# A change to a kernel

A Trainium2 kernel in Tile. Each change is traced through the code before it is run; then its result is given, and at the end why.

## The inputs

From the reference program:

~~~python
D_MODEL = 1024
BATCH = 1
SEQ = 1024
DEPTH = 1
EPS = 1e-6
D_FF = 2816
MLA_HEADS = 8
MLA_Q_RANK = 384
MLA_KV_RANK = 256
MLA_NOPE = 64
MLA_ROPE = 32
MLA_V = 64
MLA_THETA = 10000.0
MLA_WIDTH = MLA_HEADS * MLA_V
DIL_HEADS = 8
DIL_HEAD_DIM = 64
DIL_PATTERNS = ((128, 1), (512, 4), (2048, 16))
DIL_WIDTH = DIL_HEADS * DIL_HEAD_DIM
ROPE_THETA = 500000.0
ROPE_DIM = DIL_HEAD_DIM // 4
N_BRANCH = 2
Q_BLOCK = 128
NEG = -1e30
IN_SPLITS = (MLA_Q_RANK, MLA_KV_RANK, MLA_ROPE, DIL_WIDTH, DIL_WIDTH, DIL_WIDTH, N_BRANCH * D_MODEL)
IN_DIM = int(sum(IN_SPLITS))
kernel_name = 'hybrid_mla_dilated_macaron_block'
_drawn_inputs = setup_inputs
def setup_inputs(seed: int = 0) -> dict:
    key = jax.random.key(seed)
    ks = iter(jax.random.split(key, 32))
    def w(shape, fan_in):
        return jax.random.normal(next(ks), (DEPTH,) + shape, jnp.float32) * (fan_in ** -0.5)
    def gain(n):
        return 1.0 + 0.05 * jax.random.normal(next(ks), (DEPTH, n), jnp.float32)
    x = jax.random.normal(next(ks), (BATCH, SEQ, D_MODEL), jnp.float32)
    offset = jax.random.randint(next(ks), (BATCH, 1), 0, 4096, dtype=jnp.int32)
    positions = (offset + jnp.arange(SEQ, dtype=jnp.int32)[None, :]).astype(jnp.int32)
    return {
        'x': x,
        'positions': positions,
        'ffn1_pre_g': gain(D_MODEL),
        'ffn1_post_g': gain(D_MODEL),
        'ffn1_w_gate': w((D_MODEL, D_FF), D_MODEL),
        'ffn1_w_up': w((D_MODEL, D_FF), D_MODEL),
        'ffn1_w_down': w((D_FF, D_MODEL), D_FF),
        'mix_pre_g': gain(D_MODEL),
        'w_in': w((D_MODEL, IN_DIM), D_MODEL),
        'b_gate': 0.1 * jax.random.normal(next(ks), (DEPTH, N_BRANCH * D_MODEL), jnp.float32),
        'q_norm_g': gain(MLA_Q_RANK),
        'w_uq': w((MLA_Q_RANK, MLA_HEADS * (MLA_NOPE + MLA_ROPE)), MLA_Q_RANK),
        'kv_norm_g': gain(MLA_KV_RANK),
        'w_uk': w((MLA_KV_RANK, MLA_HEADS * MLA_NOPE), MLA_KV_RANK),
        'w_uv': w((MLA_KV_RANK, MLA_HEADS * MLA_V), MLA_KV_RANK),
        'w_branch_a': w((MLA_WIDTH, D_MODEL), MLA_WIDTH),
        'w_branch_b': w((DIL_WIDTH, D_MODEL), DIL_WIDTH),
        'w_out': w((D_MODEL, D_MODEL), D_MODEL),
        'mix_post_g': gain(D_MODEL),
        'ffn2_pre_g': gain(D_MODEL),
        'ffn2_post_g': gain(D_MODEL),
        'ffn2_w_gate': w((D_MODEL, D_FF), D_MODEL),
        'ffn2_w_up': w((D_MODEL, D_FF), D_MODEL),
        'ffn2_w_down': w((D_FF, D_MODEL), D_FF),
    }
def setup_inputs(seed=0):
    import zlib
    import numpy as np
    out = dict(_drawn_inputs(seed))
    spreads = {}
    factors = {'q_norm_g': 2.949, 'ffn2_post_g': 3.734}
    for name, (base, spread) in spreads.items():
        noise = np.random.default_rng([zlib.crc32(name.encode()), seed]).standard_normal(out[name].shape)
        drawn = base * np.exp(spread * noise) if base else spread * noise
        out[name] = __import__('jax').numpy.asarray(drawn.astype(out[name].dtype))
    for name, factor in factors.items():
        out[name] = (out[name] * factor).astype(out[name].dtype)
    return out
~~~

## The kernel

This version passes the check below. Parts that the changes do not touch are left out, as marked.

~~~python
import heapq
import math
import numpy as np
import concourse.bass as bass
import concourse.tile as tile
from concourse import mybir
F32 = mybir.dt.float32
F32R = mybir.dt.float32r
I32 = mybir.dt.int32
AF = mybir.ActivationFunctionType
ALU = mybir.AluOpType
AX = mybir.AxisListType
S = 1024
D = 1024
DFF = 2816
P = 128
NT = S // P
NK = D // P
EPS = 1e-6
NEG = -1e30
MAGIC = 12582912.0
C_ID = 0
C_B1 = C_ID + 128
C_B23 = C_B1 + 3 * 256
C_SEL = C_B23 + 2 * 256
C_SELT = C_SEL + 4 * 128
C_MJ = C_SELT + 4 * 128
C_INV = C_MJ + 4
C_END = C_INV + 24
def _parts(v, n, bits=12):
    r = []
    for _ in range(n - 1):
        e = math.floor(math.log2(abs(v))) - (bits - 1)
        q = math.trunc(v / 2.0**e) * 2.0**e
        r.append(q)
        v -= q
    r.append(v)
    return r
# ... lines 39 to 43 left out
    def cut(v, n):
        r = []
        for _ in range(n):
            f = float(v)
            if f == 0.0:
                r.append(0.0)
                continue
            e = math.floor(math.log2(abs(f))) - 11
            q = math.trunc(f / 2.0**e) * 2.0**e
            r.append(q)
            v -= decimal.Decimal(q)
        return r
    def residue(n):
        v = decimal.Decimal(n)
        return v - two_pi * (v / two_pi).to_integral_value()
# ... lines 59 to 84 left out
GATES_FROM = 5
class Event:
    def __init__(self, n=1):
        self.left, self.waiting = n, []
class Tokens:
    def __init__(self, n):
        self.free, self.waiting = n, []
class Plan:
    LAG = 0.2
    def __init__(self):
        self.now, self.seq = 0.0, 0
        self.heap, self.busy, self.queue = [], {}, {}
        self.alive = set()
    def _at(self, t, fn):
        self.seq += 1
        heapq.heappush(self.heap, (t, self.seq, fn))
    def spawn(self, gen, rank=5):
        self.alive.add(gen)
        self._at(self.now, lambda: self._step(gen, rank))
    def set(self, ev):
        ev.left -= 1
        if ev.left == 0:
            for fn in ev.waiting:
                self._at(self.now, fn)
            ev.waiting = []
    def release(self, tok, n=1):
        tok.free += n
        while tok.free > 0 and tok.waiting:
            tok.free -= 1
            self._at(self.now, heapq.heappop(tok.waiting)[2])
    def _step(self, gen, rank):
        while True:
            try:
                w = next(gen)
            except StopIteration:
                self.alive.discard(gen)
                return
            go = lambda: self._step(gen, rank)
            if isinstance(w, Event):
                if w.left <= 0:
                    continue
                w.waiting.append(go)
            elif isinstance(w, Tokens):
                if w.free > 0:
                    w.free -= 1
                    continue
                self.seq += 1
                heapq.heappush(w.waiting, (rank, self.seq, go))
            elif isinstance(w, tuple):
                self.seq += 1
                heapq.heappush(self.queue.setdefault(w[0], []), (rank, self.seq, w, go))
                self._serve(w[0])
            else:
                self._at(self.now + w, go)
            return
    def _serve(self, eng):
        q = self.queue.get(eng)
        if not q or self.busy.get(eng, 0.0) > self.now:
            return
        _, _, (_, dur, write), go = heapq.heappop(q)
        write()
        end = self.now + dur
        self.busy[eng] = end
        self._at(end, lambda: self._serve(eng))
        self._at(end + (2.0 if eng == "dma" else self.LAG), go)
    def run(self):
        while self.heap:
            self.now, _, fn = heapq.heappop(self.heap)
            fn()
        stuck = [(g.__name__, g.gi_frame.f_lineno) for g in self.alive]
        assert not stuck, f"processes wait for ever: {stuck}"
def build(tc, a, consts, out, dbg=None):
    from contextlib import ExitStack
    with ExitStack() as es:
        _build(tc, es, a, consts, out, dbg)
def _build(tc, es, a, consts, out, dbg):
    nc = tc.nc
    sb = es.enter_context(tc.tile_pool(name="sb", bufs=1))
    pp = es.enter_context(tc.tile_pool(name="pp", bufs=1, space=bass.MemoryType.PSUM))
    dr = es.enter_context(tc.tile_pool(name="dr", bufs=1, space=bass.MemoryType.DRAM))
    V, A, G, T = nc.vector, nc.scalar, nc.gpsimd, nc.tensor
# ... lines 166 to 168 left out
    NU = 30
    cnt = [0]
    def nm(s):
        cnt[0] += 1
        return f"{s}_{cnt[0]}"
    def slot(shape, dt=F32, name="u"):
        return sb.tile(shape, dt, tag="u", bufs=NU, name=nm(name))
    def half_slot(shape, dt=F32, name="t"):
        return sb.tile(shape, dt, tag="t", bufs=4, name=nm(name))
    def small(shape, dt=F32, name="m", bufs=4):
        return sb.tile(shape, dt, tag=f"m_{name}", bufs=bufs, name=nm(name))
    def two_banks():
        return pp.tile([P, 2, 512], F32, tag="s", bufs=2, name=nm("s"))
    def bank():
        return pp.tile([P, 512], F32, tag="b", bufs=4, name=nm("b"))
    def keep(shape, dt=F32, name="c"):
        return sb.tile(shape, dt, tag=name, name=name)
    S2 = Tokens(2)
    B1 = Tokens(4)
    def pe(cols, fn):
        return ("pe", cols / 2400.0, fn)
    def act(n, fn):
        return ("act", 0.1 + n * 0.00085, fn)
    def dve(n, fn):
        return ("dve", 0.07 + n * 0.00105, fn)
    def dve2(n, fn):
        return ("dve", 0.07 + n * 0.00058, fn)
    def pool(n, fn):
        return ("pool", 0.15 + n * 0.0021, fn)
    def dma(kb, fn):
        return ("dma", kb / 350.0, fn)
    def mm(o, terms):
        n = len(terms)
        for i, (l, r) in enumerate(terms):
            T.matmul(o, l, r, start=(i == 0), stop=(i == n - 1))
    def three(ah, al, bh, bl):
        return [(ah, bh), (ah, bl), (al, bh)]
# ... lines 206 to 209 left out
    V.memset(neg_half, -0.5)
    def rstd_steps(ssq, n, box):
        def write():
            v = small([P, 1], name="var")
            G.tensor_scalar(v, ssq, 1.0 / n, EPS, op0=ALU.mult, op1=ALU.add)
            r = small([P, 1], name="rstd")
            G.tensor_tensor(r, v, neg_half, op=ALU.pow)
            box.append(r)
        yield ("pool", 0.85, write)
    def row_bcast(src, n, name):
        t = slot([P, n], name=name)
        load(t, src[0:1, :].broadcast_to([P, n]))
        return t
    class XT:
        def __init__(self):
            self.h, self.l = [None, None], [None, None]
            self.ready = [Event() for _ in range(NT)]
        def half(self, hf):
            if self.h[hf] is None:
                self.h[hf] = sb.tile([P, NK, 512], F32R, tag="xh", bufs=2, name=nm("xh"))
                self.l[hf] = sb.tile([P, NK, 512], F32R, tag="xl", bufs=2, name=nm("xl"))
            return self.h[hf], self.l[hf]
    def transpose_split(src, hi, lo, n=4, rows=P):
        yield B1
        box = []
        def tr():
            b = bank()
            for i in range(n):
                T.transpose(b[:rows, i * P : (i + 1) * P], src(i), ident)
            box.append(b[:rows, : n * P].rearrange("p (n c) -> p n c", c=P))
        yield pe(n * 256, tr)
        yield act(n * P, lambda: A.copy(hi, box[0]))
        yield dve(n * P, lambda: V.tensor_sub(lo, box[0], hi))
        plan.release(B1)
    def prenorm(src, g, X, t, rank):
        bx, rs = [], []
        def sq():
            xn = slot([P, D], name="xn")
            ssq = small([P, 1], name="ssq")
            A.activation(xn, src, AF.Square, accum_out=ssq)
            bx.extend((xn, ssq))
        yield act(D + 100, sq)
        yield from rstd_steps(bx[1], D, rs)
        xn = bx[0]
        yield dve(D, lambda: V.scalar_tensor_tensor(xn, src, rs[0], g(), op0=ALU.mult, op1=ALU.mult))
        hf, j = divmod(t, 4)
        xh, xl = X.half(hf)
        done = Event(2)
        def part(kb):
            yield from transpose_split(
                lambda i: xn[:, (4 * kb + i) * P : (4 * kb + i + 1) * P],
                xh[:, 4 * kb : 4 * kb + 4, j * P : (j + 1) * P],
                xl[:, 4 * kb : 4 * kb + 4, j * P : (j + 1) * P],
            )
            plan.set(done)
        for kb in range(2):
            spawn(part(kb), rank)
        yield done
        plan.set(X.ready[t])
    def postnorm(y, g, res_src, dst, t, box):
        bx, rs = [], []
        def ld():
            res = slot([P, D], name="res")
            load(res, res_src[t * P : (t + 1) * P, :])
            box.append(res)
        yield dma(512, ld)
        res = box[0]
        def sq():
            junk = slot([P, D], name="junk")
            ssq = small([P, 1], name="ssq")
            A.activation(junk, y, AF.Square, accum_out=ssq)
            bx.append(ssq)
        yield act(D + 100, sq)
        yield from rstd_steps(bx[0], D, rs)
        yield dve(D, lambda: V.scalar_tensor_tensor(y, y, rs[0], g(), op0=ALU.mult, op1=ALU.mult))
        yield dve(D, lambda: V.tensor_add(res, res, y))
        spawn(iter([dma(512, lambda: load(dst[t * P : (t + 1) * P, :], res))]), 3)
    def raw_tile(w, r0, nk, c0, n):
        t = slot([P, nk, n], name="raw")
        load(t, w[r0 : r0 + nk * P, c0 : c0 + n].rearrange("(k p) c -> p k c", p=P))
        return t
    def split(src, hi, lo, n):
        yield act(n, lambda: A.copy(hi, src))
        yield pool(n, lambda: G.tensor_sub(lo, src, hi))
    class Box:
        pass
    def run_now(fn):
        fn()
        return
        yield
    NB = DFF // 256
    def ffn(X, wg, wu, wd, post, started=None):
        raw_tok, wd_raw_tok = Tokens(4), Tokens(1)
        w_tok, wd_tok, hid_tok = Tokens(3), Tokens(2), Tokens(3)
        ws = {(b, c, m): (Box(), Event()) for b in range(NB) for c in range(2) for m in range(2)}
        wds = {(b, c): (Box(), Event()) for b in range(NB) for c in range(2)}
        hid = {(b, c): (Box(), [Event(), Event()]) for b in range(NB) for c in range(2)}
        acc = [None] * NT
        last_done = Event()
        def prep_gu():
            yield 2.0
            for b in range(NB):
                raws = []
                got = Event(4)
                def one(m, kh):
                    yield raw_tok
                    bx = []
                    yield dma(512, lambda: bx.append(raw_tile((wg, wu)[m], 512 * kh, 4, 256 * b, 256)))
                    raws.append((m, kh, bx[0]))
                    plan.set(got)
                for m in range(2):
                    for kh in range(2):
                        yield from one(m, kh)
                rm = {(m, kh): r for m, kh, r in raws}
                for c in range(2):
                    for m in range(2):
                        yield w_tok
                        bx, ev = ws[b, c, m]
                        wh = slot([P, NK, P], F32R, "wh")
                        wl = slot([P, NK, P], F32R, "wl")
                        bx.w = (wh, wl)
                        for kh in range(2):
                            ks = slice(4 * kh, 4 * kh + 4)
                            yield from split(rm[m, kh][:, :, c * P : (c + 1) * P], wh[:, ks, :], wl[:, ks, :], 512)
                        plan.set(ev)
                plan.release(raw_tok, 4)
        def prep_d():
            for b in range(NB):
                for c in range(2):
                    yield wd_raw_tok
# ... lines 340 to 343 left out
                    def ld():
                        r = slot([P, D], name="rawd")
                        load(r, wd[(2 * b + c) * P : (2 * b + c + 1) * P, :])
                        rb.append(r)
                    yield dma(512, ld)
                    yield wd_tok
                    bx.h, bx.l = slot([P, D], F32R, "wdh"), slot([P, D], F32R, "wdl")
                    yield from split(rb[0], bx.h, bx.l, D)
# ... lines 352 to 357 left out
            bx = Box()
            def silu():
                bx.sg = half_slot([P, 512], name="sg")
                A.activation(bx.sg, ps[:, 0, :], AF.Silu)
            yield act(512, silu)
            def mul():
                V.tensor_mul(bx.sg, ps[:, 1, :], bx.sg)
            yield dve(512, mul)
            plan.release(S2)
            yield act(512, lambda: A.copy(hb.h[:, cs], bx.sg))
            yield dve(512, lambda: V.tensor_sub(hb.l[:, cs], bx.sg, hb.h[:, cs]))
            plan.set(ev[hf])
        def gu():
            for b in range(NB):
                order = [(c, hf) for c in range(2) for hf in range(2)]
                if b == NB - 1:
                    plan.release(w_tok)
                    order = [(c, hf) for hf in range(2) for c in range(2)]
                for c, hf in order:
                    hb = hid[b, c][0]
                    for t in range(4 * hf, 4 * hf + 4):
                        yield X.ready[t]
                    if not hasattr(hb, "h"):
                        yield hid_tok
                        hb.h, hb.l = slot([P, S], F32R, "hh"), slot([P, S], F32R, "hl")
                    yield S2
                    bs = Box()
                    for m in range(2):
                        wb, ev = ws[b, c, m]
                        yield ev
                        def write():
                            if m == 0:
                                bs.ps = two_banks()
                            wh, wl = wb.w
                            terms = []
                            for k in range(NK):
                                terms += three(wh[:, k, :], wl[:, k, :], X.h[hf][:, k, :], X.l[hf][:, k, :])
                            mm(bs.ps[:, m, :], terms)
                        yield pe(24 * 512, write)
                        if hf == 1:
                            plan.release(w_tok)
                    spawn(epi(b, c, hf, bs), 2)
        def evac(b, t, n, ps, ev):
            ns = slice(512 * n, 512 * n + 512)
            if b == 0:
                if acc[t] is None:
                    acc[t] = slot([P, D], name="acc")
                yield act(512, lambda: A.copy(acc[t][:, ns], ps))
            else:
                yield dve(512, lambda: V.tensor_add(acc[t][:, ns], acc[t][:, ns], ps))
            plan.release(B1)
            plan.set(ev)
        def finish(t, ev):
            yield ev
            yield from post(acc[t], t)
        def down():
            yield rot_ready
            for b in range(NB):
                for c in range(2):
                    yield wds[b, c][1]
                for t in range(NT):
                    if t % 4 == 0:
                        for c in range(2):
                            yield hid[b, c][1][t // 4]
                    if t == 4 and b == NB - 1 and started is not None:
                        plan.set(started)
                    ev = Event(2)
                    ts = slice(t * P, (t + 1) * P)
                    for n in range(2):
                        ns = slice(512 * n, 512 * n + 512)
                        yield B1
                        bs = Box()
                        def write():
                            bs.ps = bank()
                            terms = []
                            for c in range(2):
                                hb, wb = hid[b, c][0], wds[b, c][0]
                                terms += three(hb.h[:, ts], hb.l[:, ts], wb.h[:, ns], wb.l[:, ns])
                            mm(bs.ps, terms)
                        yield pe(6 * 512, write)
                        spawn(evac(b, t, n, bs.ps, ev), 1)
                    if b == NB - 1:
                        spawn(finish(t, ev), 3)
                plan.release(hid_tok, 2)
                plan.release(wd_tok, 2)
            plan.set(last_done)
        spawn(prep_gu(), 4)
# ... lines 445 to 448 left out
    h1 = dr.tile([S, D], F32, name="h1")
    h2 = dr.tile([S, D], F32, name="h2")
    qn_d = dr.tile([S, 768], F32, name="qn_d")
    kv_d = dr.tile([S, 1024], F32, name="kv_d")
    dq_d = dr.tile([S, 512], F32, name="dq_d")
    dk_d = dr.tile([S, 512], F32, name="dk_d")
    dv_d = dr.tile([S, 512], F32, name="dv_d")
    lg_d = dr.tile([2 * D, S], F32, name="lg_d")
    oa_d = dr.tile([512, S], F32, name="oa_d")
    ob_d = dr.tile([512, S], F32, name="ob_d")
    w_in = a["w_in"]
    X1, Xm, X2 = XT(), XT(), XT()
    gb = {}
    def gain(key, src, n, factor=None):
        def fetch():
            t = slot([P, n], name=key)
            load(t, src[0:1, :].broadcast_to([P, n]))
            gb[key] = t
        yield dma(512, fetch)
        if factor is not None:
            yield dve2(n, lambda: V.tensor_scalar(gb[key], gb[key], factor, None, op0=ALU.mult))
    def begin():
        def one(t):
            bx = []
            def ld():
                xt = slot([P, D], name="x")
                load(xt, a["x"][t * P : (t + 1) * P, :])
                bx.append(xt)
            yield dma(512, ld)
            yield from prenorm(bx[0], lambda: gb["g1"], X1, t, 3)
        spawn(one(0), 0)
        yield 0.01
        spawn(gain("g1", a["ffn1_pre_g"], D), 0)
        for t in range(1, 4):
            spawn(one(t), 1)
        yield 6.0
        for t in range(4, NT):
            spawn(one(t), 5)
    spawn(begin(), 0)
    tail1 = Event()
    norm_tok = Tokens(2)
    def post1(y, t):
        if t == 0:
            yield from gain("p1", a["ffn1_post_g"], D, 0.5)
            yield from gain("gm", a["mix_pre_g"], D)
        yield norm_tok
        bx = []
        yield from postnorm(y, lambda: gb["p1"], a["x"], h1, t, bx)
        yield from prenorm(bx[0], lambda: gb["gm"], Xm, t, 3)
        plan.release(norm_tok)
    mj = cst[:, P : P + 4]
    inv = cst[:, P + 4 : P + 28]
    shp = [P, NT, 24]
    ct = keep(shp, F32, "ct")
    st = keep(shp, F32, "st")
    nst = keep(shp, F32, "nst")
    rot_ready = Event()
    def tables():
        yield X1.ready[NT - 1]
        def fetch():
            load(cst[:, P:], consts[:, C_MJ:C_END])
            posi = keep([P, NT], I32, "posi")
            load(posi, a["positions"][0:1, :].rearrange("o (t p) -> p (o t)", p=P))
            bx.posi = posi
        bx = Box()
        yield dma(20, fetch)
        posf = keep([P, NT], F32, "posf")
        ang, k, dg, pr, pr2 = (slot(shp, name="rt") for _ in range(5))
        ops = []
        op = ops.append
        op(lambda: V.tensor_copy(posf, bx.posi))
        op(lambda: V.tensor_tensor(ang, posf[:, :, None].broadcast_to(shp), inv[:, None, :].broadcast_to(shp), op=ALU.mult))
        def wrap(v):
            op(lambda: V.tensor_scalar(k, v, 1.0 / (2.0 * math.pi), MAGIC, op0=ALU.mult, op1=ALU.add))
            op(lambda: V.tensor_scalar(k, k, MAGIC, None, op0=ALU.subtract))
            for q in TWO_PI:
                op(lambda q=q: V.scalar_tensor_tensor(v, k, -q, v, op0=ALU.mult, op1=ALU.add))
        for e, w, r in ((20, W20, pr), (8, W8, pr2)):
            big = 1.5 * 2.0 ** (23 + e)
            op(lambda big=big: V.tensor_scalar(dg, ang, big, None, op0=ALU.add))
            op(lambda big=big: V.tensor_scalar(dg, dg, big, None, op0=ALU.subtract))
            op(lambda: V.tensor_sub(ang, ang, dg))
            op(lambda e=e: V.tensor_scalar(dg, dg, 2.0**-e, None, op0=ALU.mult))
            op(lambda r=r, w=w: V.tensor_scalar(r, dg, w[0], None, op0=ALU.mult))
            wrap(r)
            op(lambda r=r, w=w: V.scalar_tensor_tensor(r, dg, w[1], r, op0=ALU.mult, op1=ALU.add))
            op(lambda r=r, w=w: V.scalar_tensor_tensor(r, dg, w[2], r, op0=ALU.mult, op1=ALU.add))
        op(lambda: V.tensor_add(pr, pr, pr2))
        wrap(ang)
        op(lambda: V.tensor_add(ang, ang, pr))
        wrap(ang)
        for dst, shift in ((st, 0.0), (ct, math.pi / 2)):
            if shift:
                op(lambda: V.tensor_scalar(ang, ang, shift, None, op0=ALU.add))
                wrap(ang)
            op(lambda: V.tensor_scalar(k, ang, 3.1415925, -3.1415925, op0=ALU.min, op1=ALU.max))
            op(lambda dst=dst: A.activation(dst, k, AF.Sin))
        op(lambda: V.tensor_scalar(nst, st, -1.0, None, op0=ALU.mult))
        for fn in ops:
            yield dve(192, fn)
        plan.set(rot_ready)
    spawn(tables(), 4)
    ffn1_done = ffn(X1, a["ffn1_w_gate"], a["ffn1_w_up"], a["ffn1_w_down"], post1, tail1)
    def rope(x, t, o, f):
        hh = x.shape[1]
        cs = ct[:, t, o : o + f]
        sn, ns = st[:, t, o : o + f], nst[:, t, o : o + f]
        bc = [P, hh, f]
        def write():
            u = small([P, hh, 2, f], name="ru", bufs=2)
            w = small([P, hh, 2, f], name="rw", bufs=2)
            G.tensor_tensor(u, x, cs[:, None, None, :].broadcast_to([P, hh, 2, f]), op=ALU.mult)
            G.tensor_tensor(w[:, :, 0, :], x[:, :, 1, :], ns[:, None, :].broadcast_to(bc), op=ALU.mult)
            G.tensor_tensor(w[:, :, 1, :], x[:, :, 0, :], sn[:, None, :].broadcast_to(bc), op=ALU.mult)
            G.tensor_tensor(x, u, w, op=ALU.add)
        yield ("pool", 0.6 + hh * f * 6 * 0.0021, write)
    proj_tok = Tokens(2)
    proj_raw = Tokens(2)
    dil_ready = Event(6)
    gate_ready = [Event(4) for _ in range(8)]
# ... lines 569 to 571 left out
    def filler_weights(gi):
        bx = fill[gi]
# ... lines 574 to 578 left out
        for c in range(2):
            yield proj_tok
            if gi < 6:
                wh, wl = slot([P, 4, 256], F32R, "wh"), slot([P, 4, 256], F32R, "wl")
                yield from split(rs[c], wh, wl, 1024)
                plan.release(proj_raw)
            else:
                wh, wl = slot([P, NK, P], F32R, "wh"), slot([P, NK, P], F32R, "wl")
                for kh in range(2):
# ... lines 588 to 593 left out
    def dil_projection(gi, turn, nxt):
        which, part = divmod(gi, 2)
        dst = (dq_d, dk_d, dv_d)[which]
        bx = fill[gi]
        yield turn
        for e in bx.ev:
            yield e
        done = Event(NT)
        def evac(t, ps):
            ob = []
            def cp():
                o = half_slot([P, 256], name="pj")
                if which == 0:
                    A.mul(o, ps[:, :256], 0.125)
                else:
                    A.copy(o, ps[:, :256])
                ob.append(o)
# ... lines 611 to 613 left out
            if which < 2:
                yield rot_ready
                yield from rope(
                    o.rearrange("p (h e) -> p h e", e=64)[:, :, 0:16].rearrange("p h (two f) -> p h two f", two=2),
# ... lines 618 to 620 left out
            plan.set(done)
        for t in range(NT):
            yield Xm.ready[t]
            yield B1
            hf, j = divmod(t, 4)
            js = slice(j * P, (j + 1) * P)
            bs = Box()
            def write():
                bs.ps = bank()
                terms = []
                for k in range(NK):
                    wh, wl = bx.w[k // 4]
                    terms += three(Xm.h[hf][:, k, js], Xm.l[hf][:, k, js], wh[:, k % 4, :], wl[:, k % 4, :])
                mm(bs.ps[:, :256], terms)
            yield pe(24 * 256, write)
# ... lines 636 to 640 left out
    def gate_projection(gi, turn, nxt):
        bx = fill[6 + gi]
        def evac(c, hf, ps):
            ob = []
            def cp():
                o = half_slot([P, 512], name="lg")
                A.copy(o, ps)
                ob.append(o)
            yield act(512, cp)
            plan.release(B1)
            r0 = 256 * gi + P * c
            yield dma(256, lambda: load(lg_d[r0 : r0 + P, 512 * hf : 512 * hf + 512], ob[0]))
            plan.set(gate_ready[gi])
        yield turn
        for c in range(2):
            yield bx.ev[c]
            for hf in range(2):
                yield B1
                bs = Box()
                def write(part):
                    wh, wl = bx.w[c]
                    if part == 0:
                        bs.ps = bank()
                    n = 0
                    k = part
                    for l, r in three(wh[:, k, :], wl[:, k, :], Xm.h[hf][:, k, :], Xm.l[hf][:, k, :]):
                        T.matmul(bs.ps, l, r, start=(part == 0 and n == 0), stop=(part == 7 and n == 2))
                        n += 1
# ... lines 669 to 673 left out
    def filler_prep():
        yield tail1
        for gi in range(14):
            if gi == 1:
                yield latent_on
                plan.release(proj_tok, 2)
            if gi == 6:
                yield gates_on
            yield from filler_weights(gi)
    def fillers():
        turns = [Event() for _ in range(15)]
        plan.set(turns[0])
        for gi in range(14):
            yield turns[gi]
            if gi < 6:
                spawn(dil_projection(gi, turns[gi], turns[gi + 1]), 7)
            else:
                spawn(gate_projection(gi - 6, turns[gi], turns[gi + 1]), 7)
    spawn(filler_prep(), 7)
    latent_on = Event()
    mla_half, gates_on = Event(), Event()
    pd_tok = Tokens(0)
    spawn(fillers(), 7)
    kr = keep([P, NT, 32], F32, "kr")
    cth, ctl = [], []
    ct_ready = [Event(5), Event(5)]
    kv_stored = Event(NT)
    def latent():
        yield ffn1_done
        gq = sb.tile([P, 640], F32, tag="gq", name="gq")
        def lg():
            load(gq[:, 0:384], a["q_norm_g"][0:1, :].broadcast_to([P, 384]))
            load(gq[:, 384:640], a["kv_norm_g"][0:1, :].broadcast_to([P, 256]))
        yield dma(50, lg)
        cn_tok = Tokens(4)
        def compress(c0, n, wn, wide, chunks, c_first):
            ws = []
# ... lines 711 to 719 left out
            for _ in range(chunks):
                cth.append(slot([P, S], F32R, "cth"))
                ctl.append(slot([P, S], F32R, "ctl"))
            cns = [None] * NT
            cn_ready = [Event(4), Event(4)]
            def evac(t, ps):
                bx, rs = Box(), []
                def sq():
                    bx.cn = half_slot([P, n], name="cn")
                    bx.ssq = small([P, 1], name="ssq2")
                    A.activation(bx.cn, ps[:, :n], AF.Square, accum_out=bx.ssq)
                yield act(n + 100, sq)
                if wide > n:
                    yield act(32, lambda: A.copy(kr[:, t, :], ps[:, n:wide]))
                yield from rstd_steps(bx.ssq, n, rs)
                g = gq[:, c0 : c0 + n]
                yield dve(n, lambda: V.scalar_tensor_tensor(bx.cn, ps[:, :n], rs[0], g, op0=ALU.mult, op1=ALU.mult))
# ... lines 737 to 742 left out
            def turn(hf, c, ev):
                yield cn_ready[hf]
                hs = slice(512 * hf, 512 * hf + 512)
                yield from transpose_split(
                    lambda i: cns[4 * hf + i][:, c * P : (c + 1) * P],
                    cth[c_first + c][:, hs].rearrange("p (n c) -> p n c", c=P),
                    ctl[c_first + c][:, hs].rearrange("p (n c) -> p n c", c=P),
                )
                plan.set(ct_ready[hf])
                plan.set(ev)
            def free(ev):
                yield ev
                plan.release(cn_tok, 4)
# ... lines 756 to 763 left out
                    def write():
                        bs.ps = bank()
                        terms = []
                        for k in range(NK):
                            wh, wl = ws[k // wn]
                            terms += three(Xm.h[hf][:, k, js], Xm.l[hf][:, k, js], wh[:, k % wn, :], wl[:, k % wn, :])
                        mm(bs.ps[:, :wide], terms)
# ... lines 771 to 782 left out
            def ld():
                r = slot([P, 768], name="raw")
                load(r, a["w_uq"][c * P : (c + 1) * P, :])
                bx.append(r)
# ... lines 787 to 797 left out
        def evac_q(t, qt, n, ps, ev):
            ns = slice(384 * n, 384 * n + 384)
            yield act(384, lambda: A.mul(qt[:, ns], ps[:, :384], qscale))
            plan.release(B1)
            plan.set(ev)
        def evac_k(t, kt, n, ps, ev):
            yield act(512, lambda: A.copy(kt[:, 512 * n : 512 * n + 512], ps))
            plan.release(B1)
            plan.set(ev)
# ... lines 807 to 814 left out
            def st_():
                load(qn_d[ts, :], qt)
                load(kv_d[ts, :], kt)
# ... lines 818 to 831 left out
                def wq2():
                    bs.ps = bank()
                    ns = slice(384 * n, 384 * n + 384)
                    terms = []
                    for c in range(3):
                        wh, wl = wuq[c]
                        terms += three(cth[c][:, ts], ctl[c][:, ts], wh[:, ns], wl[:, ns])
                    mm(bs.ps[:, :384], terms)
# ... lines 840 to 844 left out
                def wk2():
                    bs.ps = bank()
                    terms = []
                    for c in range(2):
                        wh, wl = wkv[n]
                        terms += three(cth[3 + c][:, ts], ctl[3 + c][:, ts], wh[:, c, :], wl[:, c, :])
                    mm(bs.ps, terms)
# ... lines 852 to 861 left out
            def ld():
                bx.n = slot([P, NT, 96], name="nat")
                if which == 0:
                    load(bx.n, qn_d[:, 96 * h : 96 * h + 96].rearrange("(t p) c -> p t c", p=P))
                else:
                    load(bx.n[:, :, 0:64], kv_d[:, 64 * h : 64 * h + 64].rearrange("(t p) c -> p t c", p=P))
                    G.tensor_copy(bx.n[:, :, 64:96], kr)
# ... lines 869 to 883 left out
        def ldv():
            hb.vn = half_slot([P, NT, 64], name="vn")
            load(hb.vn, kv_d[:, 512 + 64 * h : 512 + 64 * h + 64].rearrange("(t p) c -> p t c", p=P))
# ... lines 887 to 896 left out
        bx = Box()
        yield S2
        def sc():
            bx.s = two_banks()
            for n in range(2):
                ns = slice(512 * n, 512 * n + 512)
                mm(bx.s[:, n, :], three(hb.qT[0][:96, ts], hb.qT[1][:96, ts], hb.kT[0][:96, ns], hb.kT[1][:96, ns]))
        yield pe(6 * 512, sc)
        sf = bx.s.rearrange("p n c -> p (n c)")
        def mxr():
            bx.negm = small([P, 1], name="negm")
            V.tensor_reduce(bx.negm, sf, axis=AX.X, op=ALU.max, negate=True)
        yield dve(S, mxr)
        def ex():
            bx.p = slot([P, S], name="p")
            bx.den = small([P, 1], name="den")
            A.activation(bx.p, sf, AF.Exp, bias=bx.negm, accum_out=bx.den)
        yield act(S + 100, ex)
        plan.release(S2)
        def rec():
            bx.rd = small([P, 1], name="rd")
            V.reciprocal(bx.rd, bx.den)
# ... lines 919 to 941 left out
        bx = Box()
        def pv(kb):
            if kb == 0:
                bx.po = bank()
            for k in range(4):
                for hl in range(2):
                    T.matmul(
                        bx.po[:, :256], hb.vv[:, 4 * kb + k, :], pb.pt[kb][hl][:, k, :],
                        start=(kb + k + hl == 0), stop=(kb == 1 and k == 3 and hl == 1),
                    )
# ... lines 952 to 957 left out
        def cp():
            bx.o = half_slot([64, 256], name="o")
            A.copy(bx.o, bx.po[64:128, :256])
# ... lines 961 to 969 left out
        ready = [Event() for _ in range(8)]
# ... lines 971 to 990 left out
            def fin(ev):
                yield ev
                plan.set(oa_done)
                if oa_done.left == 0:
                    plan.release(pd_tok)
# ... lines 996 to 1001 left out
        bx = Box()
        def ldq():
            bx.q = half_slot([P, NT, 64], name="qd")
            load(bx.q, dq_d[:, cs].rearrange("(t p) c -> p t c", p=P))
        def ldk():
            bx.k = slot([P, NT, 2, 64], name="kd")
            for i in range(2):
                load(bx.k[:, :, i], dk_d[:, cs].rearrange("(t p) c -> p t c", p=P))
# ... lines 1010 to 1017 left out
            def tr():
                b = bank()
                for j in range(4):
                    t = 4 * hf + j
                    if i == 0:
                        T.transpose(b[:64, j * P : (j + 1) * P], bx.q[:, t, :], ident)
                    else:
                        T.transpose(b[:, j * P : (j + 1) * P], bx.k[:, t].rearrange("p i c -> p (i c)"), ident)
                bb.append(b)
# ... lines 1027 to 1043 left out
            def ldv():
                vn = bx.v = half_slot([P, NT, 64], name="vd")
                if i == 0:
                    load(vn[:, 0:7, :], dv_d[64:960, cs].rearrange("(t p) c -> p t c", p=P))
                    load(vn[0:64, 7, :], dv_d[0:64, cs])
                    load(vn[64:128, 7, :], dv_d[960:1024, cs])
                else:
                    for c in range(4):
                        load(vn[:, 2 * c : 2 * c + 2, :], dv_d[:, cs].rearrange("(t p f) c -> p f t c", p=P, f=4)[:, c])
# ... lines 1053 to 1094 left out
            def ex():
                for n in (2 * m, 2 * m + 1):
                    w = hb.p[i][n // 4][:, n % 4, :]
                    A.activation(w, w, AF.Exp, bias=negm[:, i, n : n + 1], accum_out=dn[:, i, n : n + 1])
# ... lines 1099 to 1106 left out
        for i, src in ((0, mx), (1, dn)):
# ... lines 1108 to 1113 left out
        bx = Box()
        def ex1():
            bx.x = bank()
            mm(bx.x[:, 0:16], [(dc.sel[:, c, :], z[:, c].rearrange("p i n -> p (i n)")) for c in range(4)])
# ... lines 1118 to 1125 left out
        def comb():
            V.tensor_max(mall, mx[:, 0, :], zz[:, 0, :])
            V.tensor_sub(ee[:, 0, :], mx[:, 0, :], mall)
            V.tensor_sub(ee[:, 1, :], zz[:, 0, :], mall)
# ... lines 1130 to 1133 left out
        def comb2():
            V.tensor_mul(wden[:, 0, :], ee[:, 0, :], dn[:, 0, :])
            V.tensor_mul(wden[:, 1, :], ee[:, 1, :], zz[:, 1, :])
            V.tensor_add(rd, wden[:, 0, :], wden[:, 1, :])
            V.reciprocal(rd, rd)
            V.tensor_mul(ee, ee, rd[:, None, :].broadcast_to([P, 2, 8]))
# ... lines 1140 to 1142 left out
        def ex2():
            bx.y = bank()
            for c in range(4):
                T.matmul(bx.y[:, 8 * c : 8 * c + 8], dc.selt[:, c, :], ee[:, 1, :], start=True, stop=True)
# ... lines 1147 to 1149 left out
        def pick():
            V.tensor_tensor(
                za, bx.y[:, 0:32].rearrange("p (c j) -> p c j", j=4),
                mj[:, None, :].broadcast_to([P, 8, 4]), op=ALU.mult,
            )
            V.tensor_reduce(hb.a23, za, axis=AX.X, op=ALU.add)
# ... lines 1156 to 1158 left out
    def dil_out(h, hb):
        bx = Box()
        bx.pt = {}
        def turn(i, m, ev):
            def wgt():
                for u in range(2):
                    n = 2 * m + u
                    w = hb.p[i][n // 4][:, n % 4, :]
                    f = hb.ee[:, 0, n : n + 1] if i == 0 else hb.a23[:, n : n + 1]
                    V.tensor_scalar(w, w, f, None, op0=ALU.mult)
            yield dve2(512 + 100, wgt)
            def block(n):
                if i == 1:
                    return hb.p[1][m // 2][:, 2 * (m % 2) + n % 2, P * (n // 2) : P * (n // 2) + P]
                t = 2 * m + n // 2
                o = P * (n % 2)
                if (t == 0 and n % 2 == 1) or (t == 7 and n % 2 == 0):
                    o = 64
                return hb.p[0][t // 4][:, t % 4, o : o + P]
# ... lines 1178 to 1183 left out
        for i in (0, 1):
# ... lines 1185 to 1193 left out
            for hh in range(2):
                yield evs[hh]
                pt = bx.pt[i, hh]
                def pv():
# ... lines 1198 to 1211 left out
                    if hh == 0:
                        jobs = [(0, 64, 7, 0, 1)] + [(0, P, b, 2 * b + 1, 2) for b in range(3)] + [(0, P, 3, 7, 1)]
                    else:
                        jobs = [(0, P, 3, 0, 1)] + [(0, P, 4 + b, 2 * b + 1, 2) for b in range(3)] + [(64, P, 7, 7, 1)]
                    for hl in range(2):
                        for q, (r0, r1, vb, n0, n) in enumerate(jobs):
# ... lines 1218 to 1223 left out
                            )
                yield pe(2048 if i else 3600, pv)
            if i == 0:
                f1 = o.ps.rearrange("p n c -> p (n c)")
                yield act(S, lambda: A.copy(oT[:64, :], f1[64:128, :]))
                yield dve(S, lambda: V.tensor_add(oT[:64, :], f1[:64, :], oT[:64, :]))
            else:
                tb = slot([P, S], name="tb")
                f2 = o.ps.rearrange("p n (c l) -> p l (n c)", l=256)
# ... lines 1233 to 1238 left out
    def dilated():
        yield mla_half
        yield dil_ready
        def ld():
            sels = slot([P, 8, P], name="sels")
            load(sels, consts[:, C_SEL:C_MJ].rearrange("p (c n) -> p c n", c=8))
            dc.sel, dc.selt = sels[:, 0:4], sels[:, 4:8]
            dc.b1 = slot([P, 3, 256], name="b1")
            load(dc.b1, consts[:, C_B1:C_B23].rearrange("p (n c) -> p n c", c=256))
            dc.b23 = sb.tile([P, 2, 256], F32, tag="gq", name="b23")
            load(dc.b23, consts[:, C_B23:C_SEL].rearrange("p (n c) -> p n c", c=256))
# ... lines 1250 to 1252 left out
        sco = [[Event(), Event()] for _ in range(8)]
        set_tok = Tokens(1)
        def preps():
            for h in range(8):
                yield set_tok
                yield from dil_prep(h, hbs[h], pre[h])
        def scores():
            for h in range(8):
                yield pre[h][0]
                yield pd_tok
                yield from dil_score(h, hbs[h], sco[h], set_tok)
# ... lines 1264 to 1273 left out
    def merge():
        yield ob_done
        bg = keep([P, 16], F32, "bg")
        yield dma(10, lambda: load(bg, a["b_gate"][0:1, :].rearrange("o (c p) -> p (o c)", p=P)))
        m_tok, w_tok, wd_tok = Tokens(3), Tokens(2), Tokens(2)
        t_tok = Tokens(2)
        oev = [[Event(2), Event(2)] for _ in range(2)]
        blocks = [(hf, b) for hf in range(2) for b in range(4)]
# ... lines 1282 to 1284 left out
        def take(hf, br, i):
            hs = slice(512 * hf, 512 * hf + 512)
            bx = []
            def ld():
                xh, xl = Xo.half(hf)
                r = slot([P, 2, 512], name="ro")
                load(r, (oa_d, ob_d)[br][256 * i : 256 * i + 256, hs].rearrange("(k p) c -> p k c", p=P))
                bx.extend((r, xh, xl))
            yield dma(512, ld)
            k0 = 4 * br + 2 * i
            yield from split(bx[0], bx[1][:, k0 : k0 + 2, :], bx[2][:, k0 : k0 + 2, :], 1024)
            plan.set(oev[hf][br])
        def takes():
            for hf in range(2):
                for br in range(2):
                    for i in range(2):
                        yield from take(hf, br, i)
        def prep_w():
            for hf, dd in blocks:
# ... lines 1304 to 1306 left out
                for c in range(2):
                    yield w_tok
                    wh, wl = slot([P, NK, P], F32R, "wh"), slot([P, NK, P], F32R, "wl")
                    for br in range(2):
# ... lines 1311 to 1315 left out
        def prep_out():
            for hf, dd in blocks:
                for c in range(2):
                    k = 2 * dd + c
                    yield wd_tok
                    rb = []
                    def ld():
                        r = slot([P, D], name="rawo")
                        load(r, a["w_out"][k * P : (k + 1) * P, :])
                        rb.append(r)
# ... lines 1326 to 1335 left out
                def ld():
                    g_ = half_slot([P, 512], name="ga")
                    load(g_, lg_d[D * br + P * c : D * br + P * c + P, hs])
                    ga.append(g_)
# ... lines 1340 to 1351 left out
        def branches():
            for hf, dd in blocks:
                for c in (2 * dd, 2 * dd + 1):
# ... lines 1355 to 1363 left out
                    def write():
                        bs.ps = two_banks()
                        wh, wl = wb.w
                        for br in range(2):
                            terms = []
                            for k in range(4 * br, 4 * br + 4):
                                terms += three(wh[:, k, :], wl[:, k, :], Xo.h[hf][:, k, :], Xo.l[hf][:, k, :])
                            mm(bs.ps[:, br, :], terms)
                    yield pe(24 * 512, write)
                    plan.set(done)
                    plan.release(w_tok)
        def evac(acc, first, ns, ps, ev):
            if first:
                yield act(512, lambda: A.copy(acc[:, ns], ps))
            else:
                yield dve(512, lambda: V.tensor_add(acc[:, ns], acc[:, ns], ps))
            plan.release(B1)
            plan.set(ev)
        def tail(y, t, ev):
            yield ev
            yield norm_tok
            bx = []
            yield from postnorm(y, lambda: gb["pm"], h1, h2, t, bx)
            yield from prenorm(bx[0], lambda: gb["g2"], X2, t, 3)
            plan.release(norm_tok)
        def outproj():
            acc = [None] * NT
            yield mts[0, 0][1]
            yield from gain("pm", a["mix_post_g"], D)
            yield from gain("g2", a["ffn2_pre_g"], D)
            for hf, dd in blocks:
                for c in (2 * dd, 2 * dd + 1):
                    yield mts[hf, c][1]
                    yield wod[hf, c][1]
                if hf == 1 and dd == 1:
                    plan.set(out_started)
                for j in range(4):
                    t = 4 * hf + j
                    js = slice(j * P, (j + 1) * P)
                    ev = Event(2)
                    if dd == 0:
                        acc[t] = slot([P, D], name="y")
                    for n in range(2):
                        ns = slice(512 * n, 512 * n + 512)
                        yield B1
                        bs = Box()
                        def write():
                            bs.ps = bank()
                            terms = []
                            for c in (2 * dd, 2 * dd + 1):
                                m, w = mts[hf, c][0].t, wod[hf, c][0]
                                terms += three(m[:, 0, js], m[:, 1, js], w.h[:, ns], w.l[:, ns])
                            mm(bs.ps, terms)
                        yield pe(6 * 512, write)
                        spawn(evac(acc[t], dd == 0, ns, bs.ps, ev), 2)
                    if dd == 3:
                        spawn(tail(acc[t], t, ev), 3)
                plan.release(m_tok, 2)
                plan.release(wd_tok, 2)
        spawn(takes(), 4)
        spawn(prep_w(), 5)
        spawn(prep_out(), 6)
        spawn(branches(), 6)
        spawn(outproj(), 5)
    spawn(merge(), 5)
    def post2(y, t):
        if t == 0:
            yield from gain("p2", a["ffn2_post_g"], D, 0.5)
        yield from postnorm(y, lambda: gb["p2"], h2, out, t, [])
    def second():
        yield out_started
        ffn(X2, a["ffn2_w_gate"], a["ffn2_w_up"], a["ffn2_w_down"], post2)
    spawn(second(), 5)
    plan.run()
    if dbg is not None:
        for nme, src in dict(h1=h1, h2=h2, qn=qn_d, kv=kv_d, dq=dq_d, dk=dk_d, dv=dv_d, lg=lg_d, oa=oa_d, ob=ob_d).items():
            if nme in dbg:
                load(dbg[nme], src)
_INS = [
    "x", "positions", "ffn1_pre_g", "ffn1_post_g", "ffn1_w_gate", "ffn1_w_up", "ffn1_w_down",
    "mix_pre_g", "w_in", "b_gate", "q_norm_g", "w_uq", "kv_norm_g", "w_uk", "w_uv",
    "w_branch_a", "w_branch_b", "w_out", "mix_post_g",
    "ffn2_pre_g", "ffn2_post_g", "ffn2_w_gate", "ffn2_w_up", "ffn2_w_down",
]
def kernel(**inputs):
    import concourse.bacc as bacc
    from concourse.bass_utils import run_bass_kernel_spmd
    nc = bacc.Bacc("TRN2", target_bir_lowering=False, num_devices=1)
    arrays, aps = {}, {}
    for name in _INS:
        v = np.ascontiguousarray(inputs[name])
        v = v.reshape(v.shape[1:]) if v.ndim == 3 else v
        arrays[f"in_{name}_dram"] = v
        aps[name] = nc.dram_tensor(f"in_{name}_dram", v.shape, mybir.dt.from_np(v.dtype), kind="ExternalInput").ap()
    cst = _constants()
    arrays["in_consts_dram"] = cst
    consts = nc.dram_tensor("in_consts_dram", cst.shape, F32, kind="ExternalInput").ap()
    out = nc.dram_tensor("out_0_dram", (S, D), F32, kind="ExternalOutput").ap()
# ... lines 1462 to 1466 left out
~~~

## The check

Each version is built for the chip and then run in the instruction-level simulator with its race detector on. The run must end, and the outputs must be finite and agree with the reference within bounds. A version can fail by a data race, a semaphore race, a deadlock, NaN or inf, wrong values, a read of memory that it has not written, or a refusal by the build. The simulator fills memory that was never written with NaN and refuses most reads of bytes that still belong to an earlier tile. Tile gives a tile its slot at its first write; tiles of one tag take their slots in the order in which the code first writes them, while other ready work may be reordered; a deadlock over slots is found when the kernel is built.

## Change 1, to the kernel above

~~~diff
--- before.py
+++ after.py
@@ -241,13 +241,13 @@
         yield act(n * P, lambda: A.copy(hi, box[0]))
         yield dve(n * P, lambda: V.tensor_sub(lo, box[0], hi))
         plan.release(B1)
-    def prenorm(src, g, X, t, rank):
+    def prenorm(src, g, X, t, rank, xn=None):
         bx, rs = [], []
         def sq():
-            xn = slot([P, D], name="xn")
+            sq_ = slot([P, D], name="xn") if xn is None else xn
             ssq = small([P, 1], name="ssq")
-            A.activation(xn, src, AF.Square, accum_out=ssq)
-            bx.extend((xn, ssq))
+            A.activation(sq_, src, AF.Square, accum_out=ssq)
+            bx.extend((sq_, ssq))
         yield act(D + 100, sq)
         yield from rstd_steps(bx[1], D, rs)
         xn = bx[0]
@@ -275,10 +275,11 @@
         yield dma(512, ld)
         res = box[0]
         def sq():
-            junk = slot([P, D], name="junk")
+            xn = slot([P, D], name="xn")
             ssq = small([P, 1], name="ssq")
-            A.activation(junk, y, AF.Square, accum_out=ssq)
+            A.activation(xn, y, AF.Square, accum_out=ssq)
             bx.append(ssq)
+            box.append(xn)
         yield act(D + 100, sq)
         yield from rstd_steps(bx[0], D, rs)
         yield dve(D, lambda: V.scalar_tensor_tensor(y, y, rs[0], g(), op0=ALU.mult, op1=ALU.mult))
@@ -300,7 +301,7 @@
     NB = DFF // 256
     def ffn(X, wg, wu, wd, post, started=None):
         raw_tok, wd_raw_tok = Tokens(4), Tokens(1)
-        w_tok, wd_tok, hid_tok = Tokens(3), Tokens(2), Tokens(3)
+        w_tok, wd_tok, hid_tok = Tokens(4), Tokens(2), Tokens(3)
         ws = {(b, c, m): (Box(), Event()) for b in range(NB) for c in range(2) for m in range(2)}
         wds = {(b, c): (Box(), Event()) for b in range(NB) for c in range(2)}
         hid = {(b, c): (Box(), [Event(), Event()]) for b in range(NB) for c in range(2)}
@@ -317,6 +318,8 @@
                     yield dma(512, lambda: bx.append(raw_tile((wg, wu)[m], 512 * kh, 4, 256 * b, 256)))
                     raws.append((m, kh, bx[0]))
                     plan.set(got)
+                if b == 1:
+                    yield w_tok
                 for m in range(2):
                     for kh in range(2):
                         yield from one(m, kh)
@@ -370,9 +373,10 @@
         def gu():
             for b in range(NB):
                 order = [(c, hf) for c in range(2) for hf in range(2)]
+                if b in (0, NB - 1):
+                    order = [(c, hf) for hf in range(2) for c in range(2)]
                 if b == NB - 1:
                     plan.release(w_tok)
-                    order = [(c, hf) for hf in range(2) for c in range(2)]
                 for c, hf in order:
                     hb = hid[b, c][0]
                     for t in range(4 * hf, 4 * hf + 4):
@@ -494,7 +498,7 @@
         yield norm_tok
         bx = []
         yield from postnorm(y, lambda: gb["p1"], a["x"], h1, t, bx)
-        yield from prenorm(bx[0], lambda: gb["gm"], Xm, t, 3)
+        yield from prenorm(bx[0], lambda: gb["gm"], Xm, t, 3, bx[1])
         plan.release(norm_tok)
     mj = cst[:, P : P + 4]
     inv = cst[:, P + 4 : P + 28]
@@ -1384,7 +1388,7 @@
             yield norm_tok
             bx = []
             yield from postnorm(y, lambda: gb["pm"], h1, h2, t, bx)
-            yield from prenorm(bx[0], lambda: gb["g2"], X2, t, 3)
+            yield from prenorm(bx[0], lambda: gb["g2"], X2, t, 3, bx[1])
             plan.release(norm_tok)
         def outproj():
             acc = [None] * NT
~~~

### Trace

1. Hunks in order.
 - `prenorm` gains a parameter `xn=None`; its `sq` takes a fresh tag "u" slot only when none is handed in.
 - `postnorm` renames `junk` to `xn` and appends it to `box`.
 - `w_tok` in `ffn` starts at 4 instead of 3. Each token covers `wh` and `wl`, two "u" slots of 8*128*4 = 4096 bytes.
 - `prep_gu` takes one `w_tok` at b == 1, before the raw loads.
 - `gu` walks b = 0 with hf outermost, as it already did for the last b.
 - `post1` and `tail` pass `bx[1]` to `prenorm`.

2. Is `xn` bound when `sq` reads it? `xn` is now a parameter that the generator rebinds with `xn = bx[0]`. `sq` is a closure over that variable and runs inside `yield act(D + 100, sq)`, before the rebinding. With None it makes `slot(...)`; otherwise it uses the tile. It does not assign `xn`, so no unbound local arises. The lambdas in `part` run after the rebinding and see the same tile. Closed by `bx.extend((sq_, ssq))`.

3. Is `bx[1]` the right tile? The caller's `bx` is empty; `ld` appends `res` first, and `yield dma(512, ld)` precedes `sq`, which appends `xn`. So `bx[0]` is res and `bx[1]` is xn, [P, 1024] F32. `postnorm` has an inner `bx` of its own, and `ssq` goes there as `bx[0]`. `post2` hands in `[]`, and its append is never read. The argument `bx[1]` is evaluated after the `yield from postnorm`.

4. What bytes does `xn` hold? The first Square writes y*y, which nobody reads. The second Square rewrites the whole tile from `res`. Then `scalar_tensor_tensor(xn, src, rs[0], g(), ...)` overwrites it with the normalised row, and the transposes read that. The ScalarE to ScalarE overwrite and the VectorE overwrite are on one tile, so dependency tracking orders them. No stale value reaches `X`, and the arithmetic is unchanged.

5. Does the hf-outer order at b = 0 find its weights? It is (0,0), (1,0), (0,1), (1,1). All four of `ws[0, c, m]` must exist before any `plan.release(w_tok)`, since release needs `hf == 1`. With three tokens, (c=1, m=1) would wait for ever. With `Tokens(4)`, preparation takes 4, leaving 0. Then `plan.release(raw_tok, 4)` runs and b = 1 waits at `yield w_tok`.

6. Trips with tokens. At b = 0, (0,1), m = 0 releases one, and the b == 1 wait takes it. Three more releases leave three circulating tokens, the old steady count. At b = 1 preparation uses three for c0m0, c0m1, c1m0, and c1m1 waits for the hf == 1 release of c0m0, which needs only c0. A middle trip, b = 5, is the same. At b = 10, `plan.release(w_tok)` lifts the count to four for the hf-outer order. `gu` sets that release before it yields, so the last trip is fed. `hid_tok` at 3 covers the two hid tiles of b = 0. No cycle in the planner.

7. Slots under tag "u" are not counted by the planner, so what is live in code order is to be compared with the 30; a sum above it makes a tile wait, and can deadlock. Weight side, old: at c1m0, four raws plus three pairs, 10. New at c1m0: 4 + 6 = 10. At c1m1 the raws of m = 0 had their last read in the c1m0 split, so 2 + 8 = 10. Afterwards 8, with no raws for b = 1 because the wait precedes them. When the first pair dies, 6 + 4 = 10. The fourth token raises no peak on this side.

8. Steady state of `ffn`: 10 weights and raws, 1 raw down weight, 4 down weights, 6 hid, 8 acc: 29 of 30. Without the b == 1 wait it would be 31. In the first `ffn`, `yield rot_ready` in `down` comes after `X1.ready[7]`, so the acc tiles do not meet the x and xn tiles of the opening.

9. In the norm chains the junk slot formerly died after the Square; now it lives into `prenorm`. The peak per chain was res plus junk, or res plus xn, and stays two. `norm_tok` holds two chains, so four slots. The span is longer, but one fewer new slot is requested midway, with the rest of the chain already held.

10. Does the second `ffn` overlap the merge more? `out_started` is set at hf = 1, dd = 1. `X2.ready[0..3]` may be set while outproj works on hf = 1. Formerly `gu` stopped at (0,1) for `X2.ready[4]`. Now it also does (1,0), taking a second hid pair, and `down` can evacuate t = 0..3 into four acc slots, because `rot_ready` is long set. That adds 6, less 2 for the raws of b = 0 now finished.

11. Count in that window: 8 weights, 5 down side, 4 hid, 4 acc: 21. Beside it are `pm` and `g2` (2), four y tiles and two chains (4): 31 if all four y tiles are still live with all four acc. With two tails already past `tensor_add(res, res, y)`, it is 29. The planner's times decide: raws need four serial loads of about 3.5, then four weight preparations of about 4.3, so c1m1 is ready near 33 after `out_started`. Two `gu` turns on PE are needed, at 10.2 each when free, shared with outproj and the branches. That puts the first acc near the time when the tails are well under way. The rank of `prep_d` and parts of `prep_d` and `prep_w` are left out, so the exact overlap cannot be formed.

12. PSUM: `S2` and `B1` remain held from allocation to evacuation. The hf-outer order only permutes users of `two_banks`, and each `epi` frees its token after `mul`. X halves: the b = 0 order reads `X.h[0]` twice before `X.h[1]`, and the last b alone frees X, in its old order. No new operand form appears; the Square still writes an SBUF slot on ScalarE.

13. Weighing: names, values, tokens and weight-side slots close. The riskiest new access is the early acc allocation in the second `ffn` during the tails of the merge; a slot deadlock at build is possible there but not established, since 31 needs every tail still holding its y. The b == 1 `yield w_tok` shows the weight count balanced to the slot. The forecast is a pass, with a slot deadlock as the main alternative.

Verdict before the run: it passes the check (chance of passing: 63 in 100).

### Result

The version deadlocked.

~~~text
DeadlockException: Deadlock detected!
Tile acc_2708_15702 (needed by I-15703, InstTensorCopy from kernel.py::409) is waiting for a slot of tag 'u' of pool 'sb' (bufs=30); all of that tag's slots are held by acc_2691_15614, acc_2703_15678, g2_2436_14238, hh_2630_15231, hh_2674_15494, hl_2631_15232, hl_2675_15495, mt_2652_15341, pm_2433_14226, rawd_2686_15578, rawo_2701_15669, wdh_2678_15526, wdh_2682_15565, wdl_2679_15527, wdl_2683_15566, wh_2655_15345, wh_2662_15390, wh_2667_15437, wh_2670_15454, wl_2656_15346, wl_2663_15391, wl_2668_15438, wl_2671_15455, woh_2697_15655, woh_2705_15692, wol_2698_15656, y_2581_14990, y_2586_15014,  [cut]
Tile b_2712_15724 (needed by I-15725, InstMatmult from kernel.py::203) is waiting for a slot of tag 'b' of pool 'pp' (bufs=4); all of that tag's slots are held by b_2704_15682, b_2707_15695, b_2709_15706, b_2710_15715.
If the tiles on a line above must be live at the same time, raise bufs= for their tag or give some of them another tag.
  line 1466, in kernel: with tile.TileContext(nc) as tc:
~~~

## Trying a fix

Steps 10 and 11 named this window but left out the outproj side. The message, cut after 28 of 30 holders, shows `acc_2708` at line 409 waiting beside `acc_2691`, `acc_2703`, two `y`, one `mt`, one `rawo` and three `woh`/`wol`. Bank tag "b" waits behind it. The second `ffn` must regain its old demand.

~~~diff
--- before.py
+++ after.py
@@ -302,5 +302,5 @@
     def ffn(X, wg, wu, wd, post, started=None):
         raw_tok, wd_raw_tok = Tokens(4), Tokens(1)
-        w_tok, wd_tok, hid_tok = Tokens(4), Tokens(2), Tokens(3)
+        w_tok, wd_tok, hid_tok = Tokens(3 if started is None else 4), Tokens(2), Tokens(3)
         ws = {(b, c, m): (Box(), Event()) for b in range(NB) for c in range(2) for m in range(2)}
         wds = {(b, c): (Box(), Event()) for b in range(NB) for c in range(2)}
@@ -319,5 +319,5 @@
                     raws.append((m, kh, bx[0]))
                     plan.set(got)
-                if b == 1:
+                if b == 1 and started is not None:
                     yield w_tok
                 for m in range(2):
@@ -374,5 +374,5 @@
             for b in range(NB):
                 order = [(c, hf) for c in range(2) for hf in range(2)]
-                if b in (0, NB - 1):
+                if b == NB - 1 or (b == 0 and started is not None):
                     order = [(c, hf) for hf in range(2) for c in range(2)]
                 if b == NB - 1:
@@ -1389,5 +1389,5 @@
             bx = []
             yield from postnorm(y, lambda: gb["pm"], h1, h2, t, bx)
-            yield from prenorm(bx[0], lambda: gb["g2"], X2, t, 3, bx[1])
+            yield from prenorm(bx[0], lambda: gb["g2"], X2, t, 3)
             plan.release(norm_tok)
         def outproj():
~~~

The second `ffn` stops at (0,1) for `X2.ready[4]` again, so it makes no second hid pair and no acc while outproj works. Its fourth weight pair goes too, and `tail` no longer holds its square tile through the two VectorE steps. The first `ffn` and `post1` keep the change; the message lies after them. What remains is that earlier timing shifts move the planner's order in the merge, where slots are nearly all used. Chance of passing: 86 in 100.

The patched version passed the check.

The run confirms that the four hunks together clear the deadlock; none was tested alone, and the patched version was not run on a chip. The patch cures the fault but gives up more than it shows to be needed: in the second `ffn` the early `gu` order and fourth token, and in `tail` the reused tile. "must regain its old demand" is too strong: the message shows only tag "u" full with an early acc waiting. Delaying `down` there is another place where a mend might be made.

## Why change 1 failed

Tag "u" has 30 slots, `NU = 30`, and no token counts them across stages; that comes from the code. Before change 1 the c-outermost order made (0,1) of b = 0 wait for `X2.ready[4]` to `X2.ready[7]` ahead of (1,0). `down` needs both c, so its first acc came after outproj had written its last row.

With the new order (1,0) needs only `X2.ready[0]` to `X2.ready[3]`, so `down` can ask for acc tiles while outproj still has blocks to do. In the message the third of them, `acc_2708`, finds all 30 slots taken. First writes of one tag keep code order, so every later first write under "u" waits behind it. The printed holders include `woh_2705` but no `wol` made with it. The lines of `prep_out` that make the pair are left out, so it is an inference that this `wol` was queued behind `acc_2708`, and that outproj, which needs it, could therefore free no y.

On a chip. The build stops while the instructions are being ordered, so no program exists and nothing reaches a chip.

The trace in hindsight. Step 11 went wrong, and step 13 rests on it. Step 10 found the early acc correctly, though its "adds 6, less 2" leaves out the two slots of the fourth weight pair, which cancel the 2; the 21 of step 11 does count them. But beside the 21 step 11 listed only `pm`, `g2`, four y and two chains. The tiles that it missed are visible in `r = slot([P, D], name="rawo")`, in `terms += three(m[:, 0, js], m[:, 1, js], w.h[:, ns], w.l[:, ns])` and in `plan.release(wd_tok, 2)`, which comes only after each block. With `out_started` at dd == 1, blocks dd = 1 to 3 still use them.

Step 13's "31 needs every tail still holding its y" rests on that short list and does not hold: the slots ran out with only two acc written. Four y were live: two are printed, and by name order the two holders missing after the second y can only be y too.

Step 11 then estimated the planner's times, which set the order of the first writes, and put the first acc where "the tails are well under way". That was false too: the printed holders stand in name order and have no res and no xn, so no tail was between its load and its end. Step 12's account of `B1` is true in the planner, but at the build an evacuation stuck for an SBUF slot keeps its bank.

The patched version passed with the old order back in the second `ffn` alone, and the first `ffn` kept the hf-outermost order at b = 0.

To carry over. When a loop is reordered so that a stage starts earlier and overlaps another, list every tile of the shared tag live in both stages, including the weight and raw tiles of the one still running, and compare the sum with `bufs`. A sum above `bufs` alone only makes a tile wait; it is a deadlock when no holder can be freed without a write that comes behind the waiting one. Check which wait the old order supplied for the first write of the new tiles.
